# A change to a kernel

A Trainium2 kernel in raw Bass. Each change is traced through the code before it is run; then its result is given, and at the end why.

## The inputs

From the reference program:

~~~python
D_MODEL = 1024
BATCH = 1
SEQ = 1024
DEPTH = 2
HEAD_DIM = 64
Q_HEADS = 8
KV_HEADS = 2
GROUP = Q_HEADS // KV_HEADS
ATTN_WIDTH = Q_HEADS * HEAD_DIM
KV_WIDTH = KV_HEADS * HEAD_DIM
WINDOW = 128
BLOCK = 128
POOL_WIDTH = D_MODEL - ATTN_WIDTH
POOL_WINDOWS = (2, 4, 8, 16)
POOL_GROUPS = len(POOL_WINDOWS)
POOL_GC = POOL_WIDTH // POOL_GROUPS
EVEN_IN = ATTN_WIDTH + 2 * KV_WIDTH + ATTN_WIDTH + POOL_WIDTH + POOL_WIDTH
EVEN_MIX = ATTN_WIDTH + POOL_WIDTH
CONV_WIDTH = D_MODEL
CONV_K = 31
ODD_IN = 3 * CONV_WIDTH
EPS = 1e-6
NEG = -1e30
N_EVEN = (DEPTH + 1) // 2
N_ODD = DEPTH // 2
DEPTH_2 = 1
N_META = 16
D_MIX = D_MODEL
D_ATTN = D_MIX // 2
N_ATTN_HEADS = D_ATTN // HEAD_DIM
D_CONV = D_MIX - D_ATTN
N_CONV_GROUPS = D_CONV // HEAD_DIM
CONV_WIDTH_2 = 3
D_FF = 4 * D_MODEL
Q_BLOCK = 128
EPS_2 = 1e-5
NEG_INF = -1e30
D_IN_PROJ = 3 * D_ATTN + N_ATTN_HEADS + 3 * D_CONV
_drawn_inputs = setup_inputs
def setup_inputs(seed=0):
    out = dict(first_inputs(seed))
    for name, value in second_inputs(seed + 1).items():
        if name != "x":
            out[name + "_2"] = value
    return out
def setup_inputs(seed=0):
    import zlib
    import numpy as np
    out = dict(_drawn_inputs(seed))
    spreads = {}
    factors = {'a_sinks': 3.003,
     'c_ln_b': 3.596,
     'norm_mix_g_2': 3.249,
     'out_norm_g_2': 40.784,
     'norm_mlp_g_2': 12.432,
     'final_norm_g_2': 19.163}
    for name, (base, spread) in spreads.items():
        noise = np.random.default_rng([zlib.crc32(name.encode()), seed]).standard_normal(out[name].shape)
        drawn = base * np.exp(spread * noise) if base else spread * noise
        out[name] = __import__('jax').numpy.asarray(drawn.astype(out[name].dtype))
    for name, factor in factors.items():
        out[name] = (out[name] * factor).astype(out[name].dtype)
    return out
~~~

## The kernel

This version passes the check below. Parts that the changes do not touch are left out, as marked.

~~~python
from contextlib import ExitStack
import concourse.bass as bass
from concourse import mybir
ALU = mybir.AluOpType
ACT = mybir.ActivationFunctionType
AX = mybir.AxisListType
F32 = mybir.dt.float32
F32R = mybir.dt.float32r
BF16 = mybir.dt.bfloat16
I32 = mybir.dt.int32
P = 128
S = 1024
D = 1024
KD = D // P
NB = S // P
HALF = 512
HD = 64
# ... lines 18 to 22 left out
MA = (META + HALF) // 2
DF = 4 * D
TAPS = 31
# ... lines 26 to 40 left out
OUT0, IN1, OUT1, IN2 = "out0", "in1", "out1", "in2"
N_A, N_B, N_G = "a", "b", "gate"
CONV_GROUPS = ((0, 1, 2, 3, 6, 7), (0, 1, 2, 3, 6, 7))
# ... lines 44 to 50 stand in the diff
WORDER += 2 * list(range(C_OUT0, C_IN1))
P_IN1A = len(WORDER)
WORDER += [C_IN1 + 3 * g + n for g in GLU_ORDER for n in (1, 0)]
P_IN1B = len(WORDER)
# ... lines 55 to 63 left out
P_GATEB = len(WORDER)
WORDER += [C_IN1 + 3 * g + 2 for g in range(KD)]
P_IN2A = len(WORDER)
# ... lines 67 to 82 left out
JOBS += [(n, g, 0) for g in GLU_ORDER for n in (N_B, N_A)]
JOBS += [(n, g, 1) for g in GLU_ORDER[:5] for n in (N_B, N_A)]
JOBS += [(N_G, g, 0) for g in range(KD)]
JOBS += [((N_A, N_B)[n], g, 1) for g, n in LAST_GLU]
# ... lines 87 to 92 left out
JOB = {job: n for n, job in enumerate(JOBS)}
ADDS = [P_IN1A + n for n in range(10, 16)] + [P_IN1B + n for n in range(10)] + [P_GATEA + n for n in range(8)]
ADDS += [P_IN1C, P_IN1C + 1, P_IN1B + 4, P_IN1B + 7, P_GATEA + 1, P_GATEA + 4]
ADDS += [P_IN1C + n for n in range(3, 6)] + [P_OUT1A + n for n in range(8)] + [P_GATEB + n for n in range(8)]
# ... lines 97 to 104 left out
X_IN0, X_OUT0, X_IN1, X_OUT1, X_IN2, X_MLP = 0, (8, 16), (24, 32), (40, 56), (48, 64), 72
# ... lines 106 to 118 left out
        self.sem = sem
# ... lines 120 to 124 left out
def pieces(lo, hi):
    while lo < hi:
        end = min(hi, (lo // HALF + 1) * HALF)
        yield lo, end
        lo = end
def build(nc, x, meta, weights, gains, taps, pool_w, pool_scale, conv_w, b_f, sinks, final_g, out):
    with ExitStack() as ctx:
        top = [-(-nc.sbuf_base // 64) * 64]
        def fixed(name, shape, dt=F32):
            t = nc.alloc_sbuf_tensor_at(name, shape, dt, offset=top[0])
# ... lines 135 to 137 left out
            top[0] += -(-size // 32) * 32
            return t
        def at(name, shape, offset, dt=F32):
            return nc.alloc_sbuf_tensor_at(name, shape, dt, offset=offset)
        o_x = top[0]
        X = fixed("X", [P, KD, S])
        o_xh = top[0]
# ... lines 145 to 148 left out
        o_wl = top[0]
# ... lines 150 to 152 left out
        o_rb = top[0] + 4 * META
        RBM = fixed("RBM", [P, L])
        RB = RBM[:, META:]
        IDENT = fixed("IDENT", [P, P])
# ... lines 157 to 167 left out
        o_dist = top[0]
        DIST = fixed("DIST", [P, 2 * P])
        INVC = fixed("INVC", [P, 16])
# ... lines 171 to 177 stand in the diff
        SQ = at("SQ", [P, 2, S], area + 61440)
        SSUM = at("SSUM", [P, S], area + 61440 + 8192)
        P0 = at("P0", [P, 18, S], area)
        PW = at("PW", [P, 4, P], area + 73728)
# ... lines 182 to 184 left out
        SS0 = at("SS0", [P, 2, GROUP, 2 * P], o_x + 14336)
        PT0 = at("PT0", [P, 2 * GROUP, P], o_x + 22528)
        PAD = [at(f"PAD{n}", [P, 16 + S], o_x + 14336 + 4160 * n) for n in range(2)]
# ... lines 188 to 193 stand in the diff
        TAPW = at("TAPW", [P, KD, TAPS], area + 74688)
        ONES = at("ONES", [P, P], o_dist)
        XMT = G1[0:META, 1, TAPS - 1:]
        K2 = at("K2", [P, 4, L], area + 16896)
        KL2 = at("KL2", [P, 4, L], area + 16896, F32R)
        CU = G1[:, 0:4, 0:L]
        Q2 = at("Q2", [P, 4, S], area + 33536)
        QL2 = at("QL2", [P, 4, S], area + 33536, F32R)
        VF = [at(f"VF{n}", [P, L], area + 49920 + 4160 * n) for n in range(2)]
        T2 = [at(f"T2_{n}", [P, L], area + 49920 + 4160 * n) for n in range(2)]
        CUMH = at("CUMH", [8, L], area + 58240, F32R)
        CUML = at("CUML", [8, L], area + 54080, F32R)
        KH2 = at("KH2", [P, L], o_x + 27648, F32R)
        QH2 = at("QH2", [P, S], area + 49920, F32R)
        MXH = at("MXH", [8, P], o_rt, F32R)
        MXL = at("MXL", [8, P], o_rt + 512, F32R)
        o_m = (area + 58240, o_xh + 25600)
# ... lines 211 to 217 left out
        SQ2 = [at(f"SQ2_{n}", [P, HALF], o_xh + 43008 + 2048 * n) for n in range(2)]
        PT2 = [at(f"PT2_{n}", [P, HALF], o) for n, o in enumerate((o_xh + 47104, o_s[0] + 8704, o_s[0] + 10752))]
        SL2 = [at(f"SL2_{n}", [P, HALF], o_xh + 43008 + 2048 * n, F32R) for n in range(2)]
        SH2 = [at(f"SH2_{n}", [P, HALF], area + 54080 + 2048 * n, F32R) for n in range(2)]
        HN = at("HN", [P, P], o_dist + 512, F32R)
        HSCALE = at("HSCALE", [P, 2], o_dist + 1024)
        YH = at("YH", [P, 4, L], area + 16896, F32R)
        YL = at("YL", [P, 4, S], area + 33536, F32R)
        CVH = at("CVH", [P, 4, S], o_xh + 49152, F32R)
        CVL = at("CVL", [P, 4, TAPS - 1 + S], area, F32R)[:, :, 0:L]
        XD = nc.dram_tensor("x_kept", (P, KD, S), F32, kind="Internal").ap()
        CUMD = nc.dram_tensor("cum_rows", (HEADS, 2, L), F32, kind="Internal").ap()
        AH = at("AH", [P, 2, FG, S], area, F32R)
        AL = at("AL", [P, 2, FG, S], area + 32768, F32R)
        TM = at("TM", [P, 2, S], area + 65536)
# ... lines 233 to 235 left out
        PS = ctx.enter_context(nc.psum_tensor("PS", [P, 8 * HALF], F32))
# ... lines 237 to 244 left out
        def bank(b, n=1):
            return PS[:, b * HALF:(b + n) * HALF]
        def sem(name):
            return ctx.enter_context(nc.semaphore(name))
        x_in = [sem(f"x_in{b}") for b in range(NB)]
        small_in = sem("small_in")
        taps_in = sem("taps_in")
# ... lines 252 to 259 left out
        x_hi = sem("x_hi")
        x_split = sem("x_split")
# ... lines 262 to 293 left out
        h_new = [sem("x_new_a"), sem("x_new_b")]
        h_scaled = [sem("x_scaled_a"), sem("x_scaled_b")]
        cf_ready = [sem("cf_ready_a"), sem("cf_ready_b")]
        cf_mid = [sem("cf_mid_a"), sem("cf_mid_b")]
        cn_ready = [sem("cn_ready_a"), sem("cn_ready_b")]
        cn_silu = [sem("cn_silu_a"), sem("cn_silu_b")]
        y1_ready = [sem("y1_ready_a"), sem("y1_ready_b")]
# ... lines 301 to 306 stand in the diff
        m_scaled = sem("m_scaled")
        m_turned = sem("m_turned")
        m_root = sem("m_root")
# ... lines 310 to 370 left out
        def unit2(n):
            h, r = divmod(n, PER_HEAD)
            half, i = (0, r) if r < len(UNITS2[0]) else (1, r - len(UNITS2[0]))
            at_col, tiles = 0, []
            for j in UNITS2[half][i]:
                q0 = max(half * HALF, P * j - META)
                w = (half + 1) * HALF - q0
# ... lines 378 to 401 left out
        def tokens(h):
            return slice(h * HALF, (h + 1) * HALF)
        def conv_out(h):
            return slice(0, HALF) if h == 0 else slice(TAPS - 1 + HALF, TAPS - 1 + S)
        def taps_of(h):
            return [*range(1, TAPS), 0] if h == 0 else list(range(TAPS))
# ... lines 408 to 411 left out
        def wait_freed(eng, job):
            n = JOB[job]
# ... lines 414 to 422 stand in the diff
            return bank((6, 4)[c % 2] if c < 8 else 6)[:, 0:LB]
        def slot_queries(eng, h):
            c, e = divmod(h, 2)
# ... lines 426 to 432 left out
        def _(sp):
# ... lines 434 to 440 left out
            def keep_x(k):
                if k == 0:
                    sp.wait_ge(x_split, X_IN2[1] + KD)
# ... lines 444 to 450 left out
            def extended(c):
# ... lines 452 to 457 left out
                for e in range(2):
                    own, first = slice(HD * e, HD * (e + 1)), HD * (1 - e)
                    sp.dma_start(KE[r][e][own, 0:L].bitcast(F32), KH2[own, :].bitcast(F32)).then_inc(ext_in[r], 16)
                    sp.dma_start(QE[r][e][own, :].bitcast(F32), QH2[own, :].bitcast(F32)).then_inc(ext_in[r], 16)
                    sp.dma_start(KE[r][e][first:first + 2, 0:L].bitcast(F32), CUMD[2 * c + e]).then_inc(ext_in[r], 16)
            def slots(h):
                c, e = divmod(h, 2)
# ... lines 465 to 474 left out
            def max_rows(h):
                e = h % 2
                first = HD * (1 - e) + 2
# ... lines 478 to 489 left out
            for p in range(1, P_IN2B + 6):
                load(p)
                if 6 <= p < 10:
                    sp.wait_ge(squared, KD)
                    sp.wait_ge(x_split, X_IN0 + KD)
# ... lines 495 to 536 left out
        def _(pool):
# ... lines 538 to 555 left out
            const(g.tensor_copy(IDENTB[:], IDENT[:]))
# ... lines 557 to 572 left out
            def low(p):
# ... lines 574 to 576 left out
                g.tensor_tensor(WL[:, u, :], WRAW[:, u, :], WH[:, u, :].bitcast(F32), ALU.subtract)\
# ... lines 578 to 581 left out
            def ones_and_zeros(t, e):
                first = HD * (1 - e)
                t = t[first:first + HD, :]
# ... lines 585 to 587 left out
            def init_extended(r):
                for e in range(2):
                    first = HD * (1 - e)
                    init(g.memset(KE[r][e][:, L:LP].bitcast(F32), 0.0))
                    init(g.memset(KE[r][e][first:first + HD, :].bitcast(F32), 1.0))
                    init(ones_and_zeros(QE[r][e], e))
            def init_slot(e):
                init(g.memset(KK[e][:, L:LP].bitcast(F32), 0.0))
                if e == 1:
                    init(ones_and_zeros(QM[e], e))
# ... lines 598 to 616 stand in the diff
                if i >= 2:
# ... lines 618 to 625 stand in the diff
                    low(p - 1)
# ... lines 627 to 632 stand in the diff
                    pool.wait_ge(x_kept, 16 * KD)
                    g.memset(VX[:, :, :, HD:2 * HD], 1.0).then_inc(vx_init, 1)
                    pool.wait_ge(vx_init, 1)
# ... lines 636 to 656 left out
        def _(pe):
            full = Signal(psum_full)
            def transposes_in():
                pe.wait_ge(consts, 2)
                for b in range(NB):
# ... lines 662 to 664 left out
                    for k in range(KD):
                        last = nc.tensor.transpose(slot(b)[:, k * P:(k + 1) * P], XTOK[:, b, k * P:(k + 1) * P], IDENT[:])
                    full.by(last)
            def three(dst, wh, wl, xh, xl, first, last, cols=None):
                for n, (w, v) in enumerate(((wh, xh), (wh, xl), (wl, xh))):
                    for a, b in cols or ((0, HALF), (HALF, S)):
                        m = nc.tensor.matmul(dst[:, a:b], w, v[:, a:b], start=first and n == 0,
                                             stop=last and n == 2)
                return m
            def chunk(p, x_ready, meta=False, hooks=None):
# ... lines 675 to 677 left out
                first = p < P_OUT0[0]
                pe.wait_ge(evacuated, max(use - 2, USE0) if first else use - 1)
                for k in range(KD):
                    for hook in (hooks or {}).get(k, ()):
                        hook()
                    pe.wait_ge(x_split, x_ready + k + 1)
# ... lines 684 to 692 left out
            def half_job(p, job, x_ready=None, hooks=()):
# ... lines 694 to 698 left out
                for k in range(KD):
# ... lines 700 to 702 left out
                    if x_ready is not None:
                        pe.wait_ge(x_split, x_ready + k + 1)
# ... lines 705 to 707 left out
            def front_job(p, job, before, x_ready=None, hooks=()):
# ... lines 709 to 714 left out
                for k in range(KD):
# ... lines 716 to 718 left out
                    if x_ready is not None:
                        pe.wait_ge(x_split, x_ready + k + 1)
# ... lines 721 to 763 left out
            def block0():
# ... lines 765 to 814 left out
                def keys_down(t):
# ... lines 816 to 818 left out
                    first = 1 if t < 2 else 0
# ... lines 820 to 824 left out
                def values(t):
                    n, half = divmod(t, 2)
                    first = 1 if n == 0 else 0
# ... lines 828 to 830 left out
                    for j in range(GROUP):
                        for h in range(first, 2):
                            m = nc.tensor.matmul(bank(6)[:, j * HD:(j + 1) * HD], PT0[:, 2 * j + h, :],
                                                 VT0[:, n - 1 + h, half * HD:(half + 1) * HD],
                                                 start=h == first, stop=h == 1)
                    m.then_inc(o0_ready, 1)
                def turn(t):
# ... lines 838 to 840 left out
                    for m_ in range(2):
                        m = nc.tensor.transpose(bank(7)[:, m_ * P:(m_ + 1) * P], YT0[:, t % 2, m_ * P:(m_ + 1) * P],
                                                IDENT[:])
# ... lines 844 to 858 left out
            def mean1(h, first, end):
                for i in range(first, end):
                    c = ((0, 1, 2, 3, 4, 5, 6, 7), (0, 1, 2, 3, 4, 5, 6, 7))[h][i]
                    if c == ADD_GROUP:
                        pe.wait_ge(tap_added, (TAPS - 1) * (h + 1))
                    elif (c, h) in TAP_GROUPS:
                        pe.wait_ge(group_ready, TAP_GROUPS.index((c, h)) + 1)
                    else:
                        pe.wait_ge(cf_ready[h], CONV_GROUPS[h].index(c) + 1)
                    m = nc.tensor.matmul(bank(5), ONES[:], G1[:, c, conv_out(h)], start=i == 0, stop=i == KD - 1,
                                         skip_group_check=True)
# ... lines 870 to 888 stand in the diff
                for k in range(KD):
                    m = nc.tensor.transpose(bank(7)[:, k * META:(k + 1) * META], XMT[:, k * P:(k + 1) * P],
                                            IDENT[0:META, 0:META])
# ... lines 892 to 903 left out
            def in1():
                for i in range(2 * KD):
                    hooks = {0: ((4, lambda: half_sum(1, H_POST0)),),
                             4: ((5, lambda: half_sum(1, H_PRE1)),)}.get(i, ())
                    half_job(P_IN1A + i, ((N_B, N_A)[i % 2], GLU_ORDER[i // 2], 0), X_IN1[0] if i == 0 else None, hooks)
                    if i == 0:
# ... lines 910 to 921 stand in the diff
                for i in range(6):
                    hooks = {3: ((4, lambda: half_sum(0, H_LN)),), 4: ((2, lambda: half_wide(0, H_LN)),)}.get(i, ())
                    half_job(P_IN1C + i, ((N_A, N_B)[LAST_GLU[i][1]], LAST_GLU[i][0], 1), None, hooks)
            def out1_in2():
                for k in range(KD):
                    half_job(P_OUT1A + k, (OUT1, k, 0), X_OUT1[0] if k == 0 else None)
                for k in range(KD):
# ... lines 929 to 942 stand in the diff
                    half_job(P_OUT1B + k, (OUT1, k, 1), X_OUT1[1] if k == 0 else None)
                for c in range(4):
                    hooks = {0: ((6, lambda: half_sum(1, H_POST1)),), 3: ((KD + 1, lambda: half_sum(1, H_MIX)),)}.get(c, ())
# ... lines 946 to 949 left out
                for i, c in enumerate((*range(8), *range(17, 21))):
                    half_job(P_IN2B + i, (IN2, c, 1), X_IN2[1] if i == 0 else None)
            def max_tile(h, i):
# ... lines 953 to 964 left out
                def masked(q, dst, a, b, hi):
                    m = nc.tensor.matmul(dst, q, KE[r][e][:, a:b], start=True, stop=True)
                    if b > hi - P:
                        x = max(a, hi - P)
                        m = nc.tensor.matmul(dst[:, x - a:b - a], IDENTB[:], MASKB[:, x - (hi - P):b - (hi - P)],
                                             start=False, stop=True, skip_group_check=True)
# ... lines 971 to 976 left out
            def max_turn(h):
                pe.wait_ge(m2_neg, h + 1)
                nc.tensor.transpose(bank(6)[0:NB, 0:P], SMALL[:, 32:40], IDENT[:]).then_inc(m2_turned, 1)
            def value_turn(n):
                c, g = divmod(n, 3)
# ... lines 982 to 992 left out
            def scores(n):
                h, half, tiles, width, first, last = unit2(n)
# ... lines 995 to 1003 left out
                for j, q0, a, w in tiles:
# ... lines 1005 to 1009 left out
                    if x < P:
                        y = min(P, x + w)
                        m = nc.tensor.matmul(dst[:, 0:y - x], MASKB[:], IDENTB[:, x:y], start=False, stop=True,
                                             skip_group_check=True)
                m.then_inc(s2_full, 1)
            def values(n):
                h, half, tiles, width, first, last = unit2(n)
# ... lines 1017 to 1024 left out
                for j, q0, a, w in tiles:
                    keys = min(P, L - P * j)
                    m = nc.tensor.matmul(o[:, q0 - half * HALF:q0 - half * HALF + w],
                                         VX[0:keys, j, c, HD * e:HD * e + P], PT2[n % 3][0:keys, a:a + w],
                                         start=first and j == 0, stop=last and j == tiles[-1][0],
                                         skip_group_check=True)
# ... lines 1031 to 1083 left out
            def mlp():
                def first_kind(c, use, g):
                    for j in range(FG):
# ... lines 1087 to 1093 left out
                        for k in range(KD):
                            pe.wait_ge(x_split, X_MLP + k + 1)
# ... lines 1096 to 1173 left out
        def _(act):
# ... lines 1175 to 1180 left out
            def hi(k, src, gain):
                nc.scalar.activation(XH[:, k, :], src, ACT.Copy, scale=GAINS[:, gain, k:k + 1]).then_inc(x_hi, 1)
            def half_hi(h, k, src):
                nc.scalar.activation(XH[:, k, tokens(h)], src, ACT.Copy).then_inc(x_hi, 1)
# ... lines 1185 to 1241 left out
            for h in range(2):
                for k in range(KD):
                    if h == 0 and k == 0:
                        act.wait_ge(ya_ready, UNITS0)
                    if h == 1 and k == 0:
                        act.dma_start(TAPW[:], taps).then_inc(taps_in, 16)
# ... lines 1248 to 1256 left out
            def new_squares(h, e, ks):
                for k in ks:
                    act.wait_ge(h_new[h], KD * (e == H_MIX) + k + 1)
# ... lines 1260 to 1265 left out
            def tap_products(p):
                while made[0] < 2 * TAPS:
# ... lines 1268 to 1271 left out
                    tap, col = TAPW[:, ADD_GROUP, j:j + 1], G1[:, ADD_GROUP, h * HALF + j:(h + 1) * HALF + j]
                    if i == 0:
                        wait_freed(act, (N_A, ADD_GROUP, h))
                        act.wait_ge(h_sum[1], H_PRE1 + 1)
                        if h == 1:
                            act.wait_ge(tap_added, TAPS - 1)
                        nc.scalar.activation(SSUMH[1], col, ACT.Identity, scale=tap,
                                             bias=GAINS[:, G_DWB, ADD_GROUP:ADD_GROUP + 1]).then_inc(tap_product, 1)
                    else:
                        if i >= 3:
                            act.wait_ge(tap_added, (TAPS - 1) * h + i - 2)
                        nc.scalar.activation(SQH[:, 1, i % 2, :], col, ACT.Copy, scale=tap).then_inc(tap_product, 1)
                    made[0] += 1
            def sigmoid_b(h, i):
                job = (N_B, GLU_ORDER[i], h)
                wait_full(act, job)
                freed_by(nc.scalar.activation(G1[:, GLU_ORDER[i], TAPS - 1 + h * HALF:TAPS - 1 + (h + 1) * HALF], ring(job),
                                              ACT.Sigmoid), job)
            act.wait_ge(x_split, X_OUT0[1] + KD)
            for k in range(KD):
# ... lines 1292 to 1300 left out
                if k == 6:
                    act.wait_ge(m_turned, 1)
                    for n in range(KD):
                        ins = nc.scalar.activation(XHM[:, n, 0:META], bank(7)[:, n * META:(n + 1) * META], ACT.Copy,
# ... lines 1305 to 1314 left out
            half_out(1, OUT0, H_POST0, 4)
            scaled_hi(0, H_PRE1, range(4))
            half_out(1, OUT0, H_POST0, 5)
# ... lines 1318 to 1323 stand in the diff
            sigmoid_b(0, 1)
            new_squares(1, H_PRE1, range(4, KD))
            half_root(1, H_PRE1)
            sigmoid_b(0, 2)
# ... lines 1328 to 1341 stand in the diff
                wait_full(act, job)
                freed_by(nc.scalar.activation(YG[:, g, tokens(h)], ring(job), ACT.Silu), job)
            def mid_squares(h, ks):
                for k in ks:
                    act.wait_ge(cf_mid[h], k + 1)
                    half_square(h, H_LN, k, G1[:, k, conv_out(h)])
            def gated_hi(h, between=()):
                for k in range(KD + 1):
# ... lines 1350 to 1352 left out
                    if k < KD:
                        act.wait_ge(cn_ready[h], k + 1)
                        if k >= 2:
                            act.wait_ge(x_split, X_OUT1[h] + k - 1)
                        nc.scalar.activation(bank(GATED_BANKS[h][k % 2]), G1[:, k, conv_out(h)], ACT.Silu,
# ... lines 1358 to 1361 left out
                    for at_k, run in between:
                        if at_k == k:
                            run()
# ... lines 1365 to 1372 stand in the diff
                tap_products(P_GATEA + g)
            mid_squares(0, range(4))
            sigmoid_b(1, 5)
# ... lines 1376 to 1382 left out
            def gate_b(g):
                silu_gate(1, g)
                tap_products(P_GATEB + g)
# ... lines 1386 to 1391 left out
            gate_b(1)
            gate_b(2)
            new_squares(0, H_MIX, range(4, KD))
# ... lines 1395 to 1406 stand in the diff
                nc.scalar.copy(dst[:, 0:LA], ring(job)[:, 0:LA])
                freed_by(nc.scalar.copy(dst[:, LA:LA + LB], beyond(c)), job)
            def back_copy(c, dst):
                job = (IN2, c, 1)
                wait_full(act, job)
# ... lines 1412 to 1417 stand in the diff
                    assert made[0] == 2 * TAPS
                    mid_squares(1, range(KD))
            half_root(1, H_LN)
# ... lines 1421 to 1440 left out
            def value_taken(n):
                c, g = divmod(n, 3)
# ... lines 1443 to 1451 left out
                nc.scalar.activation(out, src, ACT.Copy).then_inc(v2_taken, 1)
            for c in range(4):
# ... lines 1454 to 1459 left out
                if c == 1:
# ... lines 1461 to 1469 left out
                    nc.scalar.activation(CUMH[:], z, ACT.Copy).then_inc(cum_hi, 1)
            for n in range(3, 12):
                value_taken(n)
            def keys_hi(c):
# ... lines 1474 to 1479 left out
                nc.scalar.activation(KH2[:], K2[:, c, :], ACT.Copy).then_inc(kq_hi, 1)
            def queries_hi(c):
                if c == 0:
                    act.wait_ge(evacuated, USE[C_IN2 + I_Q] + 1)
                nc.scalar.activation(QH2[:], Q2[:, c, :], ACT.Copy).then_inc(kq_hi, 1)
            def max_hi(h):
# ... lines 1486 to 1488 left out
                nc.scalar.activation(MXH[:], bank(6)[0:NB, 0:P], ACT.Copy).then_inc(m2_hi, 1)
            def weights_of(n):
                h, half, tiles, width, first, last = unit2(n)
# ... lines 1492 to 1503 left out
            def squares_hi(m):
                act.wait_ge(o2_sq, m + 1)
                nc.scalar.activation(SH2[m % 2][:], SQ2[m % 2][:], ACT.Copy).then_inc(o2_hi, 1)
# ... lines 1507 to 1509 left out
            def heads_hi(c):
                act.wait_ge(y2_ready, c + 1)
                nc.scalar.activation(YH[:, c, 0:S], Q2[:, c, :], ACT.Copy).then_inc(y2_hi, 1)
            def conv_hi(c):
                act.wait_ge(yc_ready, c + 1)
                nc.scalar.activation(CVH[:, c, :], CU[:, c, META:], ACT.Copy).then_inc(cv_hi, 1)
# ... lines 1516 to 1556 left out
            def hidden(g, use, i=None):
                for j in range(FG):
# ... lines 1559 to 1562 left out
                    nc.scalar.activation(AH[:, g % 2, j, :], TM[:, j % 2, :], ACT.Copy).then_inc(a_hi, 1)
# ... lines 1564 to 1579 left out
        def _(dve):
            def then(ins):
                dve.wait_ge(step.sem, step.by(ins))
            def lo(x_ready, k, src, gain):
                dve.wait_ge(x_hi, x_ready + k + 1)
                v.scalar_tensor_tensor(out=XL[:, k, :], in0=src, scalar=GAINS[:, gain, k:k + 1], in1=XH[:, k, :].bitcast(F32),
                                       op0=ALU.mult, op1=ALU.subtract).then_inc(x_split, 1)
            def half_lo(h, x_ready, k, src):
                dve.wait_ge(x_hi, x_ready[h] + k + 1)
                v.tensor_tensor(XL[:, k, tokens(h)], src, XH[:, k, tokens(h)].bitcast(F32),
                                ALU.subtract).then_inc(x_split, 1)
# ... lines 1591 to 1628 left out
            for c in range(U0 + 4):
                dve.wait_ge(psum_full, USE0 + c + 1)
                v.tensor_tensor(P0[:, c, :], slot0(c), RB[:], ALU.mult).then_inc(evacuated, 1)
# ... lines 1632 to 1634 left out
            def windows(g):
# ... lines 1636 to 1645 left out
                v.scalar_tensor_tensor(out=P0[:, U0 + g, w:], in0=PAD[a][:, 16 + w:], scalar=1.0 / w,
                                       in1=P0[:, U0 + g, w:], op0=ALU.mult, op1=ALU.subtract).then_inc(pooled, 1)
# ... lines 1648 to 1650 left out
            for c in range(4):
                windows(c)
                dve.wait_ge(psum_full, USE0 + 10 + c + 1)
                v.tensor_tensor(P0[:, GA0 + c, :], slot0(10 + c), RB[:], ALU.mult).then_inc(evacuated, 1)
# ... lines 1655 to 1658 left out
            def take_gate(g):
                use = USE0 + 14 + g
                dve.wait_ge(psum_full, use + 1)
                v.tensor_tensor(P0[:, GB0 + g, :], slot(1), RB[:], ALU.mult).then_inc(evacuated, 1)
            def mixed(g):
# ... lines 1664 to 1666 left out
                v.scalar_tensor_tensor(out=gb, in0=mix_bank(g), scalar=PSCALE[:, g:g + 1], in1=gb,
                                       op0=ALU.mult, op1=ALU.mult).then_inc(pool_taken, 1)
            def maxima0(t):
# ... lines 1670 to 1685 left out
                v.tensor_tensor(SMALL[:, 32 + 4 * (t % 4):36 + 4 * (t % 4)], sinks_, mx,
                                ALU.subtract).then_inc(s0_max, 1)
# ... lines 1688 to 1703 left out
            def gate0(t):
# ... lines 1705 to 1709 left out
                v.tensor_tensor(ga, bank(7)[:, 0:2 * P].rearrange("p (a b) -> p a b", a=2), ga,
                                ALU.mult).then_inc(ya_ready, 1)
# ... lines 1712 to 1732 left out
            def add_output(h, stage, e, gain, ks):
                if stage == OUT0:
                    dve.wait_ge(x0_back, 16 * KD)
                for k in ks:
# ... lines 1737 to 1741 left out
                    if k >= 1:
                        dve.wait_ge(h_new[h], KD * (e == H_POST1) + k)
                    then(v.scalar_tensor_tensor(out=scaled, in0=y, scalar=GAINS[:, gain, k:k + 1], in1=bank(4 + h),
                                                op0=ALU.mult, op1=ALU.mult))
                    v.tensor_tensor(x_, x_, scaled, ALU.add).then_inc(h_new[h], 1)
                    if k >= 3:
                        half_add(h, e + 1, k - 2)
            def scaled_lo(h, e, x_ready, gain, ks):
                n = KD * (e == H_MIX)
                for k in ks:
                    if k == 0:
                        dve.wait_ge(h_wide[h], e + 1)
                        dve.wait_ge(h_new[h], n + KD)
                    if k < KD:
                        if k >= 2:
                            dve.wait_ge(x_split, x_ready[h] + k - 1)
                        v.scalar_tensor_tensor(out=bank(SCALED_BANKS[h, e][k % 2]), in0=X[:, k, tokens(h)],
                                               scalar=GAINS[:, gain, k:k + 1], in1=bank(4 + h), op0=ALU.mult,
                                               op1=ALU.mult).then_inc(h_scaled[h], 1)
                    if k >= 1:
                        half_lo(h, x_ready, k - 1, bank(SCALED_BANKS[h, e][(k - 1) % 2]))
            def glu(h, i):
                g = GLU_ORDER[i]
                wait_full(dve, (N_A, g, h))
# ... lines 1766 to 1768 left out
            def conv(h, g, first=0, end=TAPS):
                acc = bank(7)
                for i in range(first, end):
                    j = taps_of(h)[i]
                    src, tap = G1[:, g, h * HALF + j:(h + 1) * HALF + j], TAPW[:, g, j:j + 1]
                    if i == 0:
                        wait_freed(dve, (N_A, g, h))
                        dve.wait_ge(x_split, X_IN1[1] + KD)
# ... lines 1777 to 1794 left out
            def normed(h, between=None):
                dve.wait_ge(h_wide[h], H_LN + 1)
                dve.wait_ge(cf_mid[h], KD)
                for k in range(KD + 2):
                    if k < KD:
                        y = G1[:, k, conv_out(h)]
                        v.scalar_tensor_tensor(out=y, in0=y, scalar=GAINS[:, G_LNG, k:k + 1], in1=bank(4 + h),
                                               op0=ALU.mult, op1=ALU.mult).then_inc(cn_ready[h], 1)
                    if 1 <= k <= KD:
# ... lines 1804 to 1806 left out
                        v.tensor_tensor(y, y, YG[:, k - 1, tokens(h)], ALU.mult).then_inc(y1_ready[h], 1)
# ... lines 1808 to 1812 left out
            for k in range(1, KD):
                half_add(0, H_POST0, k)
                if k == 4:
# ... lines 1816 to 1819 left out
                    v.tensor_scalar(XMT, XMT, r, None, ALU.mult).then_inc(m_scaled, 1)
# ... lines 1821 to 1843 left out
            dve.wait_ge(taps_in, 16)
# ... lines 1845 to 1937 left out
            for c in range(4):
# ... lines 1939 to 1947 left out
                v.tensor_tensor(CU[:, c, META:], slot(use), t, ALU.mult).then_inc(evacuated, 1)
# ... lines 1949 to 1951 left out
            def heads_conv(c):
                dve.wait_ge(yc_root, c + 1)
                then(v.reciprocal(Q2[:, c, :], Q2[:, c, :]))
                v.scalar_tensor_tensor(out=CU[:, c, META:], in0=CU[:, c, META:], scalar=GAINS[:, G_OUTN, 4 + c:5 + c],
                                       in1=Q2[:, c, :], op0=ALU.mult, op1=ALU.mult).then_inc(yc_ready, 1)
# ... lines 1957 to 1965 left out
            v.tensor_tensor(CUML[:], z, CUMH[:].bitcast(F32), ALU.subtract).then_inc(cum_lo, 1)
# ... lines 1967 to 1977 left out
            def keys_lo(c):
                dve.wait_ge(kq_hi, 2 * c + 1)
                v.tensor_tensor(KL2[:, c, :], K2[:, c, :], KH2[:].bitcast(F32), ALU.subtract).then_inc(kq_lo, 1)
            def queries_lo(c):
                dve.wait_ge(kq_hi, 2 * c + 2)
                v.tensor_tensor(QL2[:, c, :], Q2[:, c, :], QH2[:].bitcast(F32), ALU.subtract).then_inc(kq_lo, 1)
            def max_part(h, i):
# ... lines 1985 to 1991 left out
                if i == NB - 1:
                    dve.wait_ge(m2_part, NB * (h + 1))
                    then(v.tensor_tensor(SMALL[:, 27:28], SMALL[:, 27:28], SMALL[:, 28:29], ALU.max))
                    v.tensor_scalar(SMALL[:, 32:40], SMALL[:, 20:28], -1.0, None, ALU.mult).then_inc(m2_neg, 1)
            def max_lo(h):
# ... lines 1997 to 1999 left out
                v.tensor_tensor(MXL[:], bank(6)[0:NB, 0:P], MXH[:].bitcast(F32), ALU.subtract).then_inc(m2_lo, 1)
# ... lines 2001 to 2015 left out
            def output2(m):
# ... lines 2017 to 2022 left out
                v.tensor_copy(Q2[own, c, half * HALF:(half + 1) * HALF], bank(2 + m % 2)[own, :]).then_inc(o2_taken, 1)
            def squares_lo(m):
                dve.wait_ge(o2_hi, m + 1)
                v.tensor_tensor(SL2[m % 2][:], SQ2[m % 2][:], SH2[m % 2][:].bitcast(F32), ALU.subtract).then_inc(o2_lo, 1)
            def norms(m):
# ... lines 2028 to 2031 left out
                v.tensor_copy(K2[own, c, half * HALF:(half + 1) * HALF], bank(4)[own, :]).then_inc(hn_kept, 1)
# ... lines 2033 to 2036 left out
            def scaled(c):
                dve.wait_ge(hn_inv, 4 * (c + 1))
                dve.wait_ge(o2_taken, 4 * (c + 1))
                v.scalar_tensor_tensor(out=Q2[:, c, :], in0=Q2[:, c, :], scalar=GAINS[:, G_OUTN, c:c + 1],
                                       in1=K2[:, c, 0:S], op0=ALU.mult, op1=ALU.mult).then_inc(y2_ready, 1)
            def heads_lo(c):
                dve.wait_ge(y2_hi, c + 1)
                v.tensor_tensor(YL[:, c, :], Q2[:, c, :], YH[:, c, 0:S].bitcast(F32), ALU.subtract).then_inc(y2_split, 1)
            def conv_lo(c):
                dve.wait_ge(cv_hi, c + 1)
                v.tensor_tensor(CVL[:, c, META:], CU[:, c, META:], CVH[:, c, :].bitcast(F32),
                                ALU.subtract).then_inc(cv_split, 1)
# ... lines 2049 to 2099 left out
            def hidden(g, use, i=None):
                n_c, n_u = (0, 0) if i is None else (i * (2 * FG), i * 24)
                def low(j):
                    dve.wait_ge(a_hi, n_c + (FG * g + j + 1))
                    v.tensor_tensor(AL[:, g % 2, j, :], TM[:, j % 2, :], AH[:, g % 2, j, :].bitcast(F32),
                                    ALU.subtract).then_inc(a_split, 1)
                for j in range(FG):
# ... lines 2107 to 2109 left out
                    v.scalar_tensor_tensor(out=TM[:, j % 2, :], in0=slot(use + j), scalar=0.0, in1=RB[:], op0=ALU.max,
                                           op1=ALU.mult).then_inc(evacuated, 1)
# ... lines 2112 to 2130 left out
            for b in range(NB):
# ... lines 2132 to 2138 left out
                v.scalar_tensor_tensor(out=OT[:, b % 4, :], in0=out_slot(b), scalar=r, in1=GFIN[:],
                                       op0=ALU.mult, op1=ALU.mult).then_inc(o_ready, 1)
# ... lines 2141 to 2193 left out
~~~

## The check

Each version is built for the chip and then run in the instruction-level simulator with its race detector on. The run must end, and the outputs must be finite and agree with the reference within bounds. A version can fail by a data race, a semaphore race, a deadlock, NaN or inf, wrong values, a read of memory that it has not written, or a refusal by the build. The simulator fills memory that was never written with NaN and refuses most reads of bytes that still belong to an earlier tile.

## Change 1, to the kernel above

~~~diff
--- before.py
+++ after.py
@@ -44,7 +44,8 @@
 TAP_GROUPS = ((4, 0), (4, 1))
 ADD_GROUP = 5
 GLU_ORDER = (4, 5, 0, 1, 2, 3, 6, 7)
-TAP_BATCH = (0, 6, 11, 16, 21, 26, TAPS)
+TAP_BATCH = (*range(0, TAPS, 4), TAPS)
+NBATCH = len(TAP_BATCH) - 1
 ORDER0 = [*range(GB0), *range(GA0, GA0 + 4), *range(GB0, GA0)]
 WORDER = [C_IN0 + n for n in ORDER0]
 P_OUT0 = (len(WORDER), len(WORDER) + KD)
@@ -171,7 +172,9 @@
         o_rt = top[0]
         RT = fixed("RT", [8, P])
         RR = fixed("RR", [8, P])
+        o_small = top[0]
         SMALL = fixed("SMALL", [P, 96])
+        TAP2 = at("TAP2", [P, TAPS, 2], o_small, F32R)
         area = top[0]
         assert area + 75904 <= nc.sbuf_usable_end, (area, nc.sbuf_usable_end)
         XTOK = at("XTOK", [P, NB, D], area)
@@ -188,6 +191,9 @@
         XD0 = nc.dram_tensor("x_kept0", (P, KD, S), F32, kind="Internal").ap()
         G1 = at("G1", [P, KD, TAPS - 1 + S], area)
         YG = at("YG", [P, KD, S], area + 33728)
+        YGR = at("YGR", [P, KD, S], area + 33728, F32R)
+        DIAG = at("DIAG", [P, KD, S // P, P], area + 33728, F32R)
+        EDGE = HALF // 2 + TAPS - 1
         SQH = at("SQH", [P, 2, 2, HALF], area + 66496)
         SSUMH = (RBM[:, 0:HALF], RBM[:, HALF:S])
         RTH = (RT, RR)
@@ -301,6 +307,8 @@
         mu_sum = sem("mu_sum")
         tap_product = sem("tap_product")
         tap_added = sem("tap_added")
+        tap_hi = sem("tap_hi")
+        tap_lo = sem("tap_lo")
         diag_ready = sem("diag_ready")
         taps_run = sem("taps_run")
         group_ready = sem("group_ready")
@@ -414,9 +422,10 @@
             eng.wait_ge(bank_free[n % 4], n // 4 + 1)
         def freed_by(ins, job):
             ins.then_inc(bank_free[JOB[job] % 4], 1)
-        def diagonal(b, n):
-            n += 6 * (b % 2)
-            return YG[:, n // 4, (n % 4) * P:(n % 4 + 1) * P]
+        def diagonal(b, n, e):
+            return DIAG[:, 2 * (b % 2) + n // 2, 2 * (n % 2) + e, :]
+        def tap_part(e, side):
+            return YGR[:, 4 + 2 * e + side, 0:EDGE]
         def max_bank(h, i):
             return 4 if h < 2 and i % 2 == 1 else 6
         def beyond(c):
@@ -598,19 +607,30 @@
             def initialized(n):
                 g.memset(SMALL[:, 95:96], 0.0).then_inc(ext_init, 1)
                 pool.wait_ge(ext_init, n)
+            def tap_lows(n):
+                c, h = TAP_GROUPS[n]
+                if n == 0:
+                    pool.wait_ge(tap_hi, 1)
+                    g.tensor_tensor(TAP2[:, :, 1], TAPW[:, c, :], TAP2[:, :, 0].bitcast(F32), ALU.subtract)\
+                        .then_inc(tap_lo, 1)
+                    pool.wait_ge(tap_lo, 1)
+                for side in range(2):
+                    first = h * HALF + side * HALF // 2
+                    pool.wait_ge(tap_hi, 2 + 2 * n + side)
+                    g.tensor_tensor(tap_part(1, side), G1[:, c, first:first + EDGE], tap_part(0, side).bitcast(F32),
+                                    ALU.subtract).then_inc(tap_lo, 1)
             def diagonals(b):
-                if b == 0:
-                    pool.wait_ge(taps_in, 16)
-                    pool.wait_ge(h_new[0], KD)
-                if b == 6:
-                    pool.wait_ge(h_new[0], 2 * KD)
+                n, part = divmod(b, NBATCH)
+                h = TAP_GROUPS[n][1]
                 if b >= 2:
                     pool.wait_ge(taps_run, b - 1)
-                (c, h), part = TAP_GROUPS[b // 6], b % 6
-                for i in range(TAP_BATCH[part], TAP_BATCH[part + 1]):
-                    j = taps_of(h)[i]
-                    g.tensor_scalar(diagonal(b, i - TAP_BATCH[part]), IDENT[:], TAPW[:, c, j:j + 1], None, ALU.mult)\
-                        .then_inc(diag_ready, 1)
+                for i in range(TAP_BATCH[part], TAP_BATCH[part + 1], 2):
+                    j, taps = taps_of(h)[i], min(2, TAPS - i)
+                    row = 2 * (b % 2) + (i - TAP_BATCH[part]) // 2
+                    pairs = TAP2[:, j:j + taps, :].rearrange("p t e -> p (t e)").bitcast(F32)
+                    g.tensor_tensor(DIAG[:, row, 0:2 * taps, :],
+                                    IDENT[:].unsqueeze(1).broadcast_to((P, 2 * taps, P)),
+                                    pairs.unsqueeze(2).broadcast_to((P, 2 * taps, P)), ALU.mult).then_inc(diag_ready, 1)
             def add_tap(n):
                 h, i = n // (TAPS - 1), n % (TAPS - 1) + 1
                 pool.wait_ge(tap_product, TAPS * h + i + 1)
@@ -618,8 +638,10 @@
                     pool.wait_ge(tap_added, n)
                 dst = SSUMH[1] if i < TAPS - 1 else G1[:, ADD_GROUP, conv_out(h)]
                 g.tensor_tensor(dst, SSUMH[1], SQH[:, 1, i % 2, :], ALU.add).then_inc(tap_added, 1)
-            BUILT = {P_IN1A + 4: (0,), P_IN1A + 6: (1,), P_IN1A + 11: (2,), P_IN1A + 13: (3,), P_IN1A + 15: (4,),
-                     P_IN1B + 1: (5,), P_GATEB + 6: (6, 7), P_IN2A + 2: range(8, 12)}
+            BUILT = {P_IN1A + 9: (0,), P_IN1A + 11: (1,), P_IN1A + 13: (2,), P_IN1A + 15: (3,), P_IN1B + 1: (4,),
+                     P_IN1B + 3: (5,), P_IN1B + 5: (6,), P_IN1B + 7: (7,), P_GATEB + 6: (8,), P_GATEB + 7: (9,),
+                     P_IN2A + 2: (10, 11), P_IN2A + 3: (12, 13), P_IN2A + 4: (14, 15)}
+            LOWS = {P_IN1A + 8: 0, P_GATEB + 5: 1}
             for p in range(P_END):
                 high(p)
                 if p >= 1:
@@ -627,6 +649,8 @@
                 for n, q in enumerate(ADDS):
                     if q == p:
                         add_tap(n)
+                if p in LOWS:
+                    tap_lows(LOWS[p])
                 for b in BUILT.get(p, ()):
                     diagonals(b)
                 if p == P_REST + 5:
@@ -870,19 +894,19 @@
                 if end == KD:
                     m.then_inc(mu_sum, 1)
             def run_taps(b):
-                n, part = divmod(b, 6)
+                n, part = divmod(b, NBATCH)
                 c, h = TAP_GROUPS[n]
+                acc = bank((6, 5)[n]).rearrange("p (s t) -> p s t", s=2)
                 if part == 0:
                     pe.wait_ge(x_split, (X_IN1[1], X_IN2[0])[h] + KD)
-                    wait_freed(pe, (N_A, c, h))
-                    if n >= 1:
-                        pe.wait_ge(group_ready, n)
-                pe.wait_ge(diag_ready, TAPS * n + TAP_BATCH[part + 1])
+                    pe.wait_ge(tap_lo, 3 + 2 * n)
+                pe.wait_ge(diag_ready, (TAPS + 1) // 2 * n + (TAP_BATCH[part + 1] + 1) // 2)
                 for i in range(TAP_BATCH[part], TAP_BATCH[part + 1]):
                     j = taps_of(h)[i]
-                    m = nc.tensor.matmul(bank(6), diagonal(b, i - TAP_BATCH[part]),
-                                         G1[:, c, h * HALF + j:(h + 1) * HALF + j], start=i == 0, stop=i == TAPS - 1,
-                                         skip_group_check=True)
+                    for t, (ed, ev) in enumerate(((0, 0), (0, 1), (1, 0))):
+                        m = nc.tensor.matmul(acc, diagonal(b, i - TAP_BATCH[part], ed),
+                                             YGR[:, 4 + 2 * ev:6 + 2 * ev, j:j + HALF // 2], start=i == 0 and t == 0,
+                                             stop=i == TAPS - 1 and t == 2, skip_group_check=True)
                 m.then_inc(taps_run, 1)
             def meta_in2():
                 pe.wait_ge(m_scaled, 1)
@@ -910,12 +934,12 @@
                         half_wide(1, H_POST0)
                     if i == 4:
                         half_wide(1, H_PRE1)
-                    if i >= 8 and i % 2 == 0:
-                        run_taps((i - 8) // 2)
+                    if i >= 10 and i % 2 == 0:
+                        run_taps((i - 10) // 2)
                 for i in range(10):
                     half_job(P_IN1B + i, ((N_B, N_A)[i % 2], GLU_ORDER[i // 2], 1), X_IN1[1] if i == 0 else None)
-                    if i in (0, 2):
-                        run_taps(4 + i // 2)
+                    if i % 2 == 0:
+                        run_taps(3 + i // 2)
                 for k in range(KD):
                     half_job(P_GATEA + k, (N_G, k, 0))
                 mean1(0, 0, KD)
@@ -929,14 +953,15 @@
                     hooks = {0: ((6, lambda: half_sum(0, H_POST1)),), 1: ((2, lambda: half_wide(0, H_POST1)),),
                              4: ((1, lambda: half_sum(0, H_MIX)),), 5: ((1, lambda: half_wide(0, H_MIX)),)}.get(k, ())
                     half_job(P_GATEB + k, (N_G, k, 1), None, hooks)
-                for b in range(6, 12):
-                    run_taps(b)
                 pe.wait_ge(m_split, 1)
-                pe.wait_ge(group_ready, 2)
+                pe.wait_ge(group_ready, 1)
                 for c in range(8):
                     hooks = ((1, lambda: half_sum(1, H_LN)), (5, lambda: half_wide(1, H_LN))) if c == 7 else ()
                     front_job(P_IN2A + c, (IN2, c, 0), (IN2, c - 2, 0) if c >= 2 else None,
                               X_IN2[0] if c == 0 else None, hooks)
+                    if c < 4:
+                        run_taps(NBATCH + 2 * c)
+                        run_taps(NBATCH + 2 * c + 1)
                     if c == 4:
                         mean1(1, 0, KD)
                 for k in range(KD):
@@ -1318,6 +1343,17 @@
             scaled_hi(0, H_PRE1, range(4, KD))
             half_out(1, OUT0, H_POST0, 6)
             half_out(1, OUT0, H_POST0, 7)
+            def tap_highs(n):
+                c, h = TAP_GROUPS[n]
+                if n == 0:
+                    nc.scalar.activation(TAP2[:, :, 0], TAPW[:, c, :], ACT.Copy).then_inc(tap_hi, 1)
+                act.wait_ge(h_new[0], KD * (n + 1))
+                wait_freed(act, (N_A, c, h))
+                if n >= 1:
+                    act.wait_ge(taps_run, NBATCH * n)
+                for side in range(2):
+                    first = h * HALF + side * HALF // 2
+                    nc.scalar.activation(tap_part(0, side), G1[:, c, first:first + EDGE], ACT.Copy).then_inc(tap_hi, 1)
             half_root(1, H_POST0)
             sigmoid_b(0, 0)
             new_squares(1, H_PRE1, range(4))
@@ -1328,14 +1364,16 @@
             scaled_hi(1, H_PRE1, range(4))
             sigmoid_b(0, 3)
             scaled_hi(1, H_PRE1, range(4, KD))
+            act.wait_ge(taps_in, 16)
+            tap_highs(0)
             tap_products(P_IN1A + 6)
             for i in range(4, KD):
                 sigmoid_b(0, i)
                 tap_products(P_IN1A + 2 * i)
             def group_out(n):
                 c, h = TAP_GROUPS[n]
-                act.wait_ge(taps_run, 6 * (n + 1))
-                nc.scalar.activation(G1[:, c, conv_out(h)], bank(6), ACT.Identity,
+                act.wait_ge(taps_run, NBATCH * (n + 1))
+                nc.scalar.activation(G1[:, c, conv_out(h)], bank((6, 5)[n]), ACT.Identity,
                                      bias=GAINS[:, G_DWB, c:c + 1]).then_inc(group_ready, 1)
             def silu_gate(h, g):
                 job = (N_G, g, h)
@@ -1365,8 +1403,7 @@
             for i in range(5):
                 sigmoid_b(1, i)
                 tap_products(P_IN1B + 2 * i)
-                if i == 2:
-                    group_out(0)
+            group_out(0)
             act.wait_ge(x_split, X_IN1[1] + KD)
             for g in range(KD):
                 silu_gate(0, g)
@@ -1395,12 +1432,12 @@
             gate_b(3)
             half_root(0, H_MIX)
             gate_b(4)
+            tap_highs(1)
             scaled_hi(0, H_MIX, range(4))
             gate_b(5)
             scaled_hi(0, H_MIX, range(4, KD))
             gate_b(6)
             gate_b(7)
-            group_out(1)
             def front_copy(c, dst):
                 job = (IN2, c, 0)
                 wait_full(act, job)
@@ -1412,6 +1449,8 @@
                 freed_by(nc.scalar.copy(dst[:, LA + LB:L], ring(job)), job)
             for c in range(4):
                 act.wait_ge(cf_ready[1], c + 1)
+                if c == 2:
+                    group_out(1)
                 front_copy(2 * c, CU[:, c, :])
                 tap_products(P_IN2A + 2 * c)
                 if c == 2:
~~~

### Trace

1. The diff in order.
 - `TAP_BATCH` becomes 0,4,...,28,31 and `NBATCH` is 8.
 - `TAP2` [P,31,2] F32R is laid over `SMALL`, taking 248 of its 384 bytes.
 - `YGR` and `DIAG` are F32R names over `YG`, and `EDGE` is 286.
 - Semaphores `tap_hi` and `tap_lo` are added.
 - `diagonal` and `tap_part` now index `DIAG` and `YGR`.
 - Pool gains `tap_lows`, a paired `diagonals`, and new `BUILT` and `LOWS` tables.
 - PE `run_taps` makes three F32R products per tap, into bank 6 for n=0 and bank 5 for n=1. Its calls move to IN1A from i=10, IN1B, and IN2A c=0..3.
 - ACT gains `tap_highs`. `group_out(0)` moves after the sigmoid loop and `group_out(1)` into the front-copy loop at c=2.

2. Diagonal indices. `row = 2 * (b % 2) + (i - TAP_BATCH[part]) // 2`.
 - For b=0, i=0 with h=0, j=1 and the pair is taps 1 and 2. Row 0 holds slots 0..3 as (tap1 hi, lo, tap2 hi, lo).
 - The reader uses row `2*(b%2)+n//2`, slot `2*(n%2)+e`. For n=1, e=1 that is slot 3, tap2 lo.
 - The last batch has i=28 (taps 29 and 30) and i=30 with `min(2, 1)` = 1 (tap 0). For h=1, i=30 gives j=30.
 - No pair crosses the wrap in `taps_of(0)`. Writer and reader match.

3. Moving operand. `tap_part(e, side)` is row 4+2e+side, columns 0..285. The matmul reads rows `4+2*ev:6+2*ev`, columns j..j+255, whose largest end is 30+256=286. Side 1 of h=1 copies from 768 to 1054, the row's end. `acc` is 2x256 = 512 fp32, one bank. The first start and last stop fall at i=0,t=0 and i=30,t=2, so one group clears the bank once.

4. Counts.
 - `diag_ready` rises 16 per group. Part 0 waits for 2, part 7 for 16, and n=1 for 18..32.
 - `tap_hi` goes 1,2,3 then 4,5. Pool waits 2+2n+side, giving 2,3,4,5.
 - `tap_lo` goes 1,2,3 then 4,5. PE waits 3, then 5.
 - Batch b reuses the rows of b-2 after `taps_run` b-1, which means batch b-2 is complete.

5. Removed waits. Do the diagonals still follow the old contents of `YG`? Pool lost `h_new[0]` at 8 and 16. ACT waits `h_new[0] >= KD*(n+1)` before the `tap_highs` activations, and Pool waits their `tap_hi` in `tap_lows` at P_IN1A+8 and P_GATEB+5, ahead of the first diagonals at +9 and +6. The `taps_in` wait likewise passes through ACT. PE lost `wait_freed`, which ACT now takes, and reaches it through `tap_lo`. All new `YG` bytes are columns 0..511, that is `tokens(0)`. Closed by those chains.

6. Could the first gate overwrite live diagonals? `silu_gate(0, g)` writes `YG[:, g, tokens(0)]` over `DIAG` and `YGR`. On ACT it follows `group_out(0)`, whose `act.wait_ge(taps_run, 8)` covers every reader. In the second group the gates write `tokens(1)`, bytes 2048..4095 of each row, while the tap data end at 2047. No overlap.

7. `TAP2` over `SMALL` columns 0..61. Printed uses there are the block-0 maxima before, and columns 20:40 in the second attention after. `initialized` touches column 95. The meta scaling that reads `r` precedes `m_turned`, which ACT waited for at k=6 before `tap_highs(0)`. The lines that name `r` are left out. The second attention follows `taps_run` 16 by way of `group_out(1)`, `mean1(1)` and IN2. No printed collision.

8. Bank 5 in the second group. Earlier users include the half-1 broadcasts and `mean1(0)`. `run_taps(8)` waits `x_split` 48+8=56, after the half-0 layer norm and H_MIX splitting. `mean1(1)` writes bank 5 only after waiting for `group_ready` 2, which is incremented by ACT's read of the bank. Bank 6 would collide with `beyond(c)` for even c, and the change avoids it. The PSUM page of the Trainium skill makes two engines on one bank and quadrant at once an error; here semaphores separate them.

9. `G1` hazards. `group_out(0)` writes 0:512 and `tap_highs(1)` reads from 512. `group_out(1)` writes 542:1054 after `taps_run` 16, hence after Pool's reads of `G1`. `front_copy(0)` and the later even copies into `CU` touch groups 0..3 only. The odd jobs' destinations are left out; PE issues IN2 job 1 only after `run_taps(8)` has waited `tap_lo` 5, so even a write to group 4 would follow both readers.

10. Pool and PE order in the first group. Pool blocks at P_IN1A+8 for `tap_hi` 3. ACT needs `sigmoid_b(0,3)`, job 6, and Pool has already issued `low(7)`. Batch 2 at +13 needs `taps_run` 1, after job 10, with `low(12)` issued. Batch 7 at IN1B+7 needs `taps_run` 6, after IN1B i=4. No cycle.

11. Second group. Pool at GATEB+5 needs ACT past `gate_b(4)`, with `low(4)` issued. Batches 10 and 11 at IN2A+2 need `taps_run` 9 and 10, after front job 0. Batches 14 and 15 at IN2A+4 need 13 and 14, after job 2, with `low(3)` issued. PE job 3 needs job 1's bank, freed in code left out.

12. Could ACT's `group_out(1)` at c=2 deadlock? It needs batch 15, built at IN2A+4 after that position's `add_tap`. ACT has by then run `tap_products(P_IN2A+2)`. Product i waits for only add i-2 of its half, so products can lead. The rest of `ADDS` and the stopping test of `tap_products` are left out, so a cycle is possible but not shown. `mid_squares(1)` needs `mean1(1)` after front job 4, whose predecessor job 2 was copied at c=1. No printed line closes a cycle.

13. Operands. Pool reads and writes SBUF only. Broadcast steps of 0 are on inputs. F32R outputs with F32 bitcast inputs match `WL`. Three hi/lo products match `three`, so the small lo-by-lo term alone is dropped, as elsewhere.

14. Forecast. The riskiest new access is the placing of `DIAG` and `YGR` over `YG`, closed by `h_new[0]` through `tap_hi` and by `taps_run` 8 before the gates. The remaining doubt is the unseen add schedule against `group_out(1)`, which would show as a hang. The printed lines support a pass.

Verdict before the run: it passes the check (chance of passing: 68 in 100).

### Result

The version failed with a data race.

~~~text
PsumBankConflict: PSUM bank conflict (core 0): PE WRITE(PS) and the earlier Activation READ(PS) both use PSUM bank 6, partitions 0-31, and nothing orders them: the earlier instruction is Activation instruction #383 and engine PE is only synchronized with Activation instructions through #379.
Prior Instruction I-14101 : ACT Activation wait:S[x_scaled_a]>=16 out=[dt.float32r@XHM_50_set+7296:[[8320, 128], [1, 512]]] in=[dt.float32@PS_set+3072:[[4096, 128], [1, 512]], 0, 1, 0] func=ActivationFunctionType.Copy  update:S[x_hi]++1
Current Instruction I-5888 :  PE Matmult out=[dt.float32@PS_set+3072:[[4096, 128], [1, 264]]] in=[dt.float32r@XHM_50_set+264:[[8320, 128], [1, 264]], dt.float32r@WH_54_set:[[3072, 128], [1, 128]]] start_tensor_calc=True stop_tensor_calc=False tile_size=(128, 128) tile_position=(0, 0) 
~~~

## Trying a fix

Offset 3072 bytes-as-elements is bank 6. ACT #383, waiting for `x_scaled_a` 16, is the k=7 activation of `scaled_hi(0, H_MIX, ...)`; PE's `front_job` for (IN2, 0, 0) writes bank 6 through `beyond(0)` and is synchronized through #379 only. Its k=0 product needs just `x_split` 49. Formerly `run_taps(6)` waited for 56 and `group_ready` 2 followed; the change put `run_taps(8)` behind that job and lowered the wait to 1. PE must have `x_split` 56 first: each `half_lo` follows its `x_hi`, so that covers both engines. The same slip stands at `mean1(1, 0, KD)`: it starts bank 5 at i=0 but waits for `group_ready` 2 only at i=4, while `group_out(1)` may still read bank 5. Front job 4 needs only job 2's copy, issued before `group_out(1)`.

~~~diff
--- before.py
+++ after.py
@@ -956,4 +956,5 @@
                 pe.wait_ge(m_split, 1)
                 pe.wait_ge(group_ready, 1)
+                pe.wait_ge(x_split, X_IN2[0] + KD)
                 for c in range(8):
                     hooks = ((1, lambda: half_sum(1, H_LN)), (5, lambda: half_wide(1, H_LN))) if c == 7 else ()
@@ -964,4 +965,5 @@
                         run_taps(NBATCH + 2 * c + 1)
                     if c == 4:
+                        pe.wait_ge(group_ready, 2)
                         mean1(1, 0, KD)
                 for k in range(KD):
~~~

`x_split` 56 puts front job 0 after every H_MIX access to bank 6, and `group_ready` 2 puts `mean1(1)` after the bank 5 read. Neither wait asks for anything that PE did not already need a few instructions later: front job 0 itself reaches 56, and `mean1(1)` reaches 2 at i=4, so no new cycle is expected. The unseen schedule of products and adds around `group_out(1)`, and left-out copies, could still show a hang or a second race. Chance of passing: 77 in 100.

The patched version passed the check.

The run passes, so the check finds neither the bank 6 conflict nor a hang; the `group_ready` 2 wait was not run alone, and the patched version was not run on a chip. The patch cures the fault, giving up overlap of front job 0 with the splits and of the first four `mean1(1)` products with `group_out(1)`. "every H_MIX access to bank 6" holds for half 0 alone: half 1 splits from 64. The body of `front_job` was guessed.

## Why change 1 failed

The Trainium skill's PSUM page decides the case: two engines may not use one bank and quadrant at once, whatever the addresses. Before the change the wait for `x_split` in `run_taps(6)` protected these lines, as it stood ahead of all front jobs. For bank 5 the same rule holds, and a read must also finish before a `start` product overwrites it. That page reports error 1004 and wrong reads, so an overlap would harm a chip too.

The trace in hindsight. Step 5 listed removed waits but left out the two that mattered: `group_ready` falling from 2 to 1, and the deleted `run_taps` loop with its wait for 56. Step 8 did cite "`run_taps(8)` waits `x_split` 48+8=56", yet that call now stands after front job 0, so it protects nothing there. The printed `scaled_lo` writes `bank(SCALED_BANKS...)`, whose table is left out along with the body of `scaled_hi`, and `beyond(0)` is bank 6; that pairing was never questioned.

Step 8 is also false where it says `mean1(1)` "writes bank 5 only after waiting for `group_ready` 2". In the failing version that wait comes at i=4; i=0 to 3 wait only for `cf_ready` and write bank 5. No printed line orders those four writes after the bank 5 read in `group_out(1)`. The run did not report that race, and the body of `front_job` is left out, so it is read from the code and not shown by a message; the added wait rules it out. The closing words of step 8, "here semaphores separate them", therefore have no printed support for bank 5, and the message refutes them for bank 6 at front job 0.

Step 5 is also loose where it puts the `h_new[0]` wait before the `tap_highs` activations: for n=0 the activation into `TAP2` stands ahead of that wait, though it writes nothing in `YG`. The possible hang of step 12 did not appear: the patched version ran to its end.

To carry over. When a block of work is moved behind a PSUM writer, list every wait the block carried and ask which reads and writes of that writer's bank by other engines those waits covered. For a wait inside a loop, check which trips write before it.
